# A change to a kernel

A Trainium2 kernel in raw Bass. Each change is traced through the code before it is run; then its result is given, and at the end why.

## The inputs

From the reference program:

~~~python
D_MODEL = 1024
BATCH = 1
SEQ = 1024
DEPTH = 1
CHUNK = 64
HEAD_DIM = 64
SB_HEADS = D_MODEL // 4 // HEAD_DIM
SB_WIDTH = SB_HEADS * HEAD_DIM
SB_BLOCK = 128
LRU_WIDTH = D_MODEL // 2
LRU_BLOCKS = 8
LRU_BLOCK_DIM = LRU_WIDTH // LRU_BLOCKS
LRU_C = 8.0
CONV_WIDTH = 4
SWA_HEADS = D_MODEL // 4 // HEAD_DIM
SWA_KV_HEADS = 2
SWA_GROUP = SWA_HEADS // SWA_KV_HEADS
SWA_WIDTH = SWA_HEADS * HEAD_DIM
SWA_KV_WIDTH = SWA_KV_HEADS * HEAD_DIM
WINDOW = 128
WINDOW_CHUNKS = WINDOW // CHUNK
REL_BUCKETS = 32
REL_MAX_DIST = 128
D_MIX = SB_WIDTH + LRU_WIDTH + SWA_WIDTH
D_IN = 3 * SB_WIDTH + 2 * LRU_WIDTH + SWA_WIDTH + 2 * SWA_KV_WIDTH
D_FF = 4 * D_MODEL
EPS = 1e-6
NEG_INF = -1e30
kernel_name = "hymba_style_sb_rglru_swa_encoder"
_drawn_inputs = setup_inputs
def setup_inputs(seed: int = 0) -> dict:
    key = jax.random.key(seed)
    ks = jax.random.split(key, 20)
    f32 = jnp.float32
    L = DEPTH
    def nrm(k, shape, scale):
        return jax.random.normal(k, shape, f32) * scale
    def gain(k, shape):
        return 1.0 + 0.05 * jax.random.normal(k, shape, f32)
    a0 = jax.random.uniform(ks[10], (L, LRU_WIDTH), f32, 0.9, 0.999)
    return {
        "x": jax.random.normal(ks[0], (BATCH, SEQ, D_MODEL), f32),
        "g_pre_mix": gain(ks[1], (L, D_MODEL)),
        "w_in": nrm(ks[2], (L, D_MODEL, D_IN), D_MODEL ** -0.5),
        "conv_w": nrm(ks[3], (L, CONV_WIDTH, LRU_WIDTH), CONV_WIDTH ** -0.5),
        "conv_b": nrm(ks[4], (L, LRU_WIDTH), 0.01),
        "lru_wa": nrm(ks[5], (L, LRU_BLOCKS, LRU_BLOCK_DIM, LRU_BLOCK_DIM), LRU_BLOCK_DIM ** -0.5),
        "lru_ba": nrm(ks[6], (L, LRU_WIDTH), 0.01),
        "lru_wx": nrm(ks[7], (L, LRU_BLOCKS, LRU_BLOCK_DIM, LRU_BLOCK_DIM), LRU_BLOCK_DIM ** -0.5),
        "lru_bx": nrm(ks[8], (L, LRU_WIDTH), 0.01),
        "lru_lambda": jnp.log(a0) - jnp.log1p(-a0),
        "swa_sinks": nrm(ks[9], (L, SWA_HEADS), 0.5),
        "rel_bias": nrm(ks[11], (REL_BUCKETS, SWA_HEADS), 0.5),
        "g_group": gain(ks[12], (L, D_MIX)),
        "w_out": nrm(ks[13], (L, D_MIX, D_MODEL), D_MIX ** -0.5),
        "g_post_mix": gain(ks[14], (L, D_MODEL)),
        "g_pre_mlp": gain(ks[15], (L, D_MODEL)),
        "w_ff_in": nrm(ks[16], (L, D_MODEL, D_FF), D_MODEL ** -0.5),
        "w_ff_out": nrm(ks[17], (L, D_FF, D_MODEL), D_FF ** -0.5),
        "g_post_mlp": gain(ks[18], (L, D_MODEL)),
    }
def setup_inputs(seed=0):
    import zlib
    import numpy as np
    out = dict(_drawn_inputs(seed))
    spreads = {}
    factors = {'lru_ba': 41.591, 'lru_bx': 29.392, 'swa_sinks': 200.0}
    for name, (base, spread) in spreads.items():
        noise = np.random.default_rng([zlib.crc32(name.encode()), seed]).standard_normal(out[name].shape)
        drawn = base * np.exp(spread * noise) if base else spread * noise
        out[name] = __import__('jax').numpy.asarray(drawn.astype(out[name].dtype))
    for name, factor in factors.items():
        out[name] = (out[name] * factor).astype(out[name].dtype)
    return out
~~~

## The kernel

This version passes the check below. Parts that the changes do not touch are left out, as marked.

~~~python
import math
from contextlib import ExitStack
import numpy as np
import concourse.bass as bass
from concourse import mybir
F32 = mybir.dt.float32
F32R = mybir.dt.float32r
U32 = mybir.dt.uint32
ALU = mybir.AluOpType
ACT = mybir.ActivationFunctionType
AX_X = mybir.AxisListType.X
P = 128
BANK = 512
S = 1024
D = 1024
HEAD = 64
CHUNK = 64
DFF = 4 * D
LRU_TILES = 4
EPS = 1e-6
NEG_INF = -1e30
SIGN = 0x80000000
LRU_C = 8.0
CONV_WIDTH = 4
SCALE = 1.0 / math.sqrt(HEAD)
GELU_C = 2.0 * math.sqrt(2.0 / math.pi)
TOK = S // P
KD = D // P
HALVES = S // BANK
GRANULE = 256
IN_COLS = [768, 1024, 1280, 1536, 0, 256, 512, 1792, 2048]
N_IN = len(IN_COLS)
OUT_K = 4
N_OUT = 4
FILL_BANKS = 13
FF_STEP = 512
N_STEPS = DFF // FF_STEP
G0 = N_IN + N_OUT
REL_BUCKETS = 32
REL_SPAN = 3 * CHUNK - 1
def bucket_onehot():
    starts = [0, 1, 2, 3, 4, 5, 6, 7, 8, 12, 16, 23, 32, 46, 64, 91]
    table = np.zeros((REL_BUCKETS, REL_SPAN + 1), np.float32)
    for m in range(REL_SPAN):
        rel = m - (2 * CHUNK - 1)
        bucket = sum(abs(rel) >= s for s in starts) - 1
        table[bucket + (REL_BUCKETS // 2 if rel > 0 else 0), m] = 1.0
    return table
def encoder_layer(nc, x, g_pre_mix, w_in, conv_w, conv_b, lru_wa, lru_ba, lru_wx, lru_bx,
                  lru_lambda, swa_sinks, rel_bias, g_group, w_out, g_post_mix, g_pre_mlp,
                  w_ff_in, w_ff_out, g_post_mlp, onehot, out):
    h_dram = nc.dram_tensor("h_spill", [S, D], F32, kind="Internal").ap()
    rel_dram = nc.dram_tensor("rel_row", [4, REL_SPAN + 1], F32, kind="Internal").ap()
    with ExitStack() as ctx:
        K = 1024
        base = (nc.sbuf_base + 31) // 32 * 32
        ACT_AT, W_AT, STAGE_AT, Y_AT, X_AT, WORK_AT, CONST_AT = (
# ... lines 58 to 60 left out
        def at(name, shape, offset, dt=F32):
            return nc.alloc_sbuf_tensor_at(name, shape, dt, offset=offset)
        def const(name, width):
            t = at(name, [P, width], cursor[0])
            cursor[0] += (4 * width + 31) // 32 * 32
            return t
        def sem(name):
            return ctx.enter_context(nc.semaphore(name))
# ... lines 69 to 72 left out
        cvshift = at("cvshift", [P, TOK, P], ACT_AT + 12 * K)
        sb_e = at("sb_e", [P, 2, 2, BANK], ACT_AT + 16 * K)
        sb_l = at("sb_l", [P, 2, 2, BANK], ACT_AT + 24 * K)
        sb_w = at("sb_w", [P, 2, 2, BANK], ACT_AT + 32 * K)
        sb_carry = at("sb_carry", [P, 2, BANK], X_AT + 32 * K)
        neg_tri = at("neg_tri", [P, P], X_AT + 36 * K)
        neg_ones = at("neg_ones", [P, P], X_AT + 36 * K + 512)
# ... lines 80 to 103 left out
        conv_w_c = const("conv_w_c", CONV_WIDTH * LRU_TILES)
        conv_b_c = const("conv_b_c", LRU_TILES)
        ba_c = const("ba_c", LRU_TILES)
        bx_c = const("bx_c", LRU_TILES)
        lam_c = const("lam_c", LRU_TILES)
        lam_t = const("lam_t", LRU_TILES)
        decay_c = const("decay_c", LRU_TILES)
        neg_decay_c = const("neg_decay_c", LRU_TILES)
        sink_c = const("sink_c", 4)
        rel_c = const("rel_c", 4)
        eps_c = const("eps_c", 1)
        sumsq = const("sumsq", TOK)
        var = const("var", 3 * TOK)
        ln_var = const("ln_var", 3 * TOK)
        rs0 = const("rs0", 3 * TOK)
        rs_t = const("rs_t", 3 * TOK)
        rstd = const("rstd", 3 * TOK)
        m_row = const("m_row", 2 * TOK)
        sink_e = const("sink_e", 2 * TOK)
        den = const("den", 2 * TOK)
        assert cursor[0] <= nc.sbuf_top
        gate_w = work[:, 5, :].rearrange("p (m c f) -> p m c f", m=2, c=LRU_TILES)
        onehot_c = work[0:REL_BUCKETS, 0, 0:REL_SPAN + 1]
        rel_row = work[0:4, 1, 0:REL_SPAN + 1]
        flip = work[0:CHUNK, 3, 0:P]
        rel_slide = work[0:CHUNK, 2, 0:4 * P].rearrange("p (h k) -> p h k", h=4)
        ps = ctx.enter_context(nc.psum_tensor("ps", [P, 8, BANK], F32))
        x_loaded = [sem(f"x_loaded{i}") for i in range(2)]
        gain_loaded, consts_loaded = sem("gain_loaded"), sem("consts_loaded")
        stage_loaded = [sem(f"stage_loaded{i}") for i in range(2)]
        w_hi_ready, w_lo_ready = sem("w_hi_ready"), sem("w_lo_ready")
        tables_ready, flip_ready = sem("tables_ready"), sem("flip_ready")
        gate_w_zero, gate_w_loaded = sem("gate_w_zero"), sem("gate_w_loaded")
        rel_summed, rel_copied, rel_stored, rel_back = (
            sem("rel_summed"), sem("rel_copied"), sem("rel_stored"), sem("rel_back"))
        band_ready, band_copied = sem("band_ready"), sem("band_copied")
        lam_abs, lam_ln, lam_done = sem("lam_abs"), sem("lam_ln"), sem("lam_done")
        sumsq_ready, rs0_ready, rstd_ready = (
            sem("sumsq_ready"), sem("rs0_ready"), sem("rstd_ready"))
        rs_spread, rs_row_ready, eps_ready = (
            sem("rs_spread"), sem("rs_row_ready"), sem("eps_ready"))
        xt_ready, u_hi_ready, u_lo_ready = (
            sem("xt_ready"), sem("u_hi_ready"), sem("u_lo_ready"))
        proj_ready, proj_copied = sem("proj_ready"), sem("proj_copied")
        conv_ready, gates_ready, gate_sig = (
            sem("conv_ready"), sem("gates_ready"), sem("gate_sig"))
        gelu_poly, gelu_sig, gelu_used = sem("gelu_poly"), sem("gelu_sig"), sem("gelu_used")
        decay_ready, one_minus, root_ready, lru_done = (
            sem("decay_ready"), sem("one_minus"), sem("root_ready"), sem("lru_done"))
        v_turned, v_copied, cv_shifted = sem("v_turned"), sem("v_copied"), sem("cv_shifted")
        win_scores, win_max, win_exp, win_probs = (
            sem("win_scores"), sem("win_max"), sem("win_exp"), sem("win_probs"))
        win_turned, win_pt, win_out, win_copied = (
            sem("win_turned"), sem("win_pt"), sem("win_out"), sem("win_copied"))
        z_ready, z_abs, sp_ln, log_raw, log_masked = (
# ... lines 159 to 179 left out
        def proj_tile(g, n):
            if g < 4:
                return xr[:, 2 * g + n, :]
            if g < 8:
                return y[:, 2 * (g - 4) + n, :]
            return xr[:, 8 + n, :]
# ... lines 186 to 192 left out
        def w_slot(t, slot, kind):
            v = t[:, slot, :]
            return (v.rearrange("p (k n) -> p k n", k=KD) if kind == "in"
                    else v.rearrange("p (k n) -> p k n", k=OUT_K))
        TILE_SETS = ((0, 1), (2, 3), (4, 5), (6,), (7,))
        N_SETS = len(TILE_SETS)
        GROUPS = ((2, 3, 4, 5), (6, 7), (0, 1))
        Y0 = 6 * TOK
        def banks_out(n):
            return TOK * (n if n <= 2 else 2 * n - 2)
        def tile_copied(g, n):
            return 4 * g + 3 + n
        def slot_free(eng, g, q=None, m=None):
            if q is None:
                if 2 <= g < N_IN + 2:
                    eng.wait_ge(proj_ready, 4 * (g - 1))
                elif g >= N_IN + 2:
                    eng.wait_ge(y_ready, banks_out(g - 1 - N_IN))
            elif m == 1:
                eng.wait_ge(y_ready, Y0 + 16 * q)
            elif m < 4:
                eng.wait_ge(hid_ready, 8 * q + 4 * (m - 1))
            else:
                eng.wait_ge(y_ready, Y0 + 16 * q + 8)
        SB = [(p, half, j, max(0, P * j - BANK * half))
              for p in range(2) for half in range(HALVES)
              for j in reversed(range(4 * (half + 1)))]
        def first_of_chain(s):
            return s == 0 or SB[s][:2] != SB[s - 1][:2]
        def last_of_chain(s):
            return s == len(SB) - 1 or SB[s][:2] != SB[s + 1][:2]
        def chain_of(s):
            return 2 * SB[s][0] + SB[s][1]
        def diagonal(s):
            return SB[s][2] * P >= SB[s][1] * BANK
        def masked(eng, s, raw, on_diagonal):
            if diagonal(s):
                eng.wait_ge(on_diagonal, sum(diagonal(r) for r in range(s + 1)))
            else:
                eng.wait_ge(raw, s + 1)
        def carries(s):
            return sum(not last_of_chain(r) for r in range(s + 1))
        def adds(s):
            return sum(not first_of_chain(r) for r in range(s + 1))
        FILL = [([], []) for _ in SB]
        FILL_FROM = 4
        N_EARLY = 0
        k = 0
        for s in range(FILL_FROM, len(SB)):
            for slot in range(2):
                for _ in range(2 if slot == 0 or s % 3 else 1):
                    if slot and k == 0 or N_EARLY == FILL_BANKS:
                        break
                    FILL[s][slot].append((N_EARLY, k))
                    k = (k + 1) % OUT_K
                    if k == 0:
                        N_EARLY += 1
                        break
        assert k == 0
        def bank_out(n):
            return 5 if n < N_EARLY else 4 + n % 4
        def early(s):
            return sum(k == OUT_K - 1 for slots in FILL[:s] for slot in slots for _, k in slot)
        MIX_STEPS = (8, 10)
        SPLIT_STEP = next((s for s in range(len(SB)) if early(s) >= TOK), len(SB))
        @block.sync
        def _(sp):
            def half_granule(dst, src, piece, slot):
                if not (isinstance(piece, int) and piece < 2):
                    sp.wait_ge(w_lo_ready, piece - 1)
                sp.dma_start(dst, src).then_inc(stage_loaded[slot], 16)
            def load_in(g, w, col):
                for s in range(2):
                    half_granule(stage[:, s, :].rearrange("p (k n) -> p k n", k=4),
                                 w[BANK * s:BANK * (s + 1), bass.ds(col, GRANULE)]
                                 .rearrange("(k p) n -> p k n", p=P), 2 * g + s, s)
            def load_out(g, w, rows, col):
                for s in range(2):
                    half_granule(stage[:, s, :].rearrange("p (k n) -> p k n", k=2),
                                 w[bass.ds(rows[s], 2 * P), col:col + BANK]
                                 .rearrange("(k p) n -> p k n", p=P), 2 * g + s, s)
            for half in range(2):
                for i in range(4 * half, 4 * half + 4):
                    sp.dma_start(y[:, i, :], x[0, P * i:P * (i + 1), :])\
                        .then_inc(x_loaded[half], 16)
                load_in(half, w_in[0], IN_COLS[half])
            sp.dma_start(onehot_c, onehot).then_inc(consts_loaded, 16)
            sp.dma_start(rel_c[0:REL_BUCKETS, :], rel_bias).then_inc(consts_loaded, 16)
            with nc.allow_non_contiguous_dma(reason="small vectors of one element a partition"):
                for dst, src in ((g_pre_mlp_c, g_pre_mlp), (g_group_c, g_group)):
                    sp.dma_start(dst[:, :], src[0].rearrange("(k p) -> p k", p=P))\
                        .then_inc(consts_loaded, 16)
                for dst, src in ((conv_b_c, conv_b), (ba_c, lru_ba), (bx_c, lru_bx),
                                 (lam_c, lru_lambda)):
                    sp.dma_start(dst[:, :], src[0].rearrange("(c p) -> p c", p=P))\
                        .then_inc(consts_loaded, 16)
                sp.dma_start(conv_w_c[:, :].rearrange("p (w c) -> p w c", w=CONV_WIDTH),
                              conv_w[0].rearrange("w (c p) -> p w c", p=P))\
                    .then_inc(consts_loaded, 16)
            sp.dma_start(sink_c[:, :], swa_sinks.partition_broadcast(P))\
                .then_inc(consts_loaded, 16)
            sp.wait_ge(gate_w_zero, 1)
            for m, w in enumerate((lru_wa, lru_wx)):
                for blk in range(2 * LRU_TILES):
                    r = HEAD * (blk % 2)
                    sp.dma_start(gate_w[r:r + HEAD, m, blk // 2, r:r + HEAD], w[0, blk])\
                        .then_inc(gate_w_loaded, 16)
            for g in range(2, N_IN):
                load_in(g, w_in[0], IN_COLS[g])
                if g == 2:
                    sp.wait_ge(rel_copied, 1)
                    sp.dma_start(rel_dram, rel_row).then_inc(rel_stored, 16)
# ... lines 305 to 347 left out
        N_CONST_LOADS = 10
# ... lines 349 to 351 left out
            def after(ins):
                n[0] += 1
                ins.then_inc(pool_step, 1)
                pool.wait_ge(pool_step, n[0])
# ... lines 356 to 377 left out
            def sum_squares(grp, tiles):
                pool.wait_ge(grp_sq, sum(len(x) for x in GROUPS[:grp + 1]))
                while len(tiles) > 1:
                    for a, b in zip(tiles[0::2], tiles[1::2]):
                        ins = nc.gpsimd.tensor_tensor(a, a, b, ALU.add)
                        if len(tiles) > 2:
                            after(ins)
                    tiles = tiles[0::2]
                ins.then_inc(sq_summed, 1)
# ... lines 387 to 392 left out
            def keep_before(t):
                return nc.gpsimd.affine_select(out=t, in_=t, compare_op=ALU.is_gt, fill=0.0,
                                               base=0, pattern=[[0, 2], [1, P]],
                                               channel_multiplier=-1)
            def weights_mask(s):
                if diagonal(s):
                    b, c0 = s % 2, SB[s][3]
                    pool.wait_ge(w_raw, s + 1)
                    keep_before(sb_w[:, b, :, c0:c0 + P]).then_inc(w_masked, 1)
# ... lines 402 to 404 left out
                    keep_before(sb_l[:, s % 2, :, c0:c0 + P]).then_inc(log_masked, 1)
                if s:
                    weights_mask(s - 1)
                if s == 1:
                    sum_squares(1, [work[:, 4, :], work[:, 5, :]])
            weights_mask(len(SB) - 1)
            sum_squares(2, [work[:, 4, :], work[:, 5, :]])
            pool.wait_ge(rows_loaded, 16)
            for i in range(TOK - 1):
                pool.wait_ge(y_added, banks_out(3) + 2 * (i + 1))
                nc.gpsimd.tensor_tensor(y_gained[:, i, :], y[:, i, :], work[:, 4, :], ALU.mult)\
                    .then_inc(y_gain_done, 1)
            pool.wait_ge(rows_loaded, 32)
            pool.wait_ge(hid_ready, 8 * N_STEPS)
            for i in range(TOK - 1):
                pool.wait_ge(y_added, Y0 + 16 * (N_STEPS - 1) + 8 + i + 1)
                nc.gpsimd.tensor_tensor(out_gained[:, i, :], y[:, i, :], work[:, 4, :], ALU.mult)\
                    .then_inc(out_gain_done, 1)
        @block.tensor
        def _(pe):
            def three_passes(dst, stat, mov, first, last):
                nc.tensor.matmul(dst, stat[0], mov[0], start=first, stop=False)
                nc.tensor.matmul(dst, stat[0], mov[1], start=False, stop=False)
                return nc.tensor.matmul(dst, stat[1], mov[0], start=False, stop=last)
            def turn_inputs(first, half, ks=range(KD)):
                for k in ks:
                    t = KD * half + k
                    if k == 0 and first == 0:
                        pe.wait_ge(x_loaded[half], 64)
                    elif k == 0:
                        pe.wait_ge(h_ready, 4 * (half + 1))
                    if t >= 4:
                        pe.wait_ge(u_lo_ready, first + t - 3)
                    elif first:
                        pe.wait_ge(y_added, Y0 - 3 + t)
                    for i in range(4):
                        mm = nc.tensor.transpose(ps[:, 4 + t % 4, P * i:P * (i + 1)],
                                                 y[:, 4 * half + i, P * k:P * (k + 1)], ident[:, :])
                    mm.then_inc(xt_ready, 1)
            def feature_major(slot, n, half, last_inc, first=None, g=None):
                whi, wlo = w_slot(w_hi, slot, "in"), w_slot(w_lo, slot, "in")
                for k in range(KD):
                    if first is not None:
                        pe.wait_ge(u_lo_ready, first + KD * half + k + 1)
                        if k % 4 == 0:
                            pe.wait_ge(w_lo_ready, 2 * g + k // 4 + 1)
                    cols = slice(P * n, P * (n + 1))
                    toks = slice(BANK * half, BANK * (half + 1))
                    mm = three_passes(ps[:, 2 * n + half, :],
                                      (whi[:, k, cols], wlo[:, k, cols]),
                                      (act_hi[:, k, toks], act_lo[:, k, toks]),
                                      k == 0, k == KD - 1)
                mm.then_inc(last_inc, 1)
            def first_granule(first, g, inc):
                turn_inputs(first, 0)
                feature_major(g % 2, 0, 0, inc, first, g)
                turn_inputs(first, 1, range(4))
                feature_major(g % 2, 1, 0, inc)
                turn_inputs(first, 1, range(4, KD))
                feature_major(g % 2, 0, 1, inc, first, g)
                pe.wait_ge(rstd_ready, 1 if first == 0 else 2 + N_SETS)
                if first == 0:
                    pe.wait_ge(tables_ready, 1)
                for i in range(TOK):
# ... lines 469 to 472 left out
                feature_major(g % 2, 1, 1, inc)
            def token_major(slot, a_hi, a_lo, s, ks, bank, first=0, last=OUT_K - 1):
                whi, wlo = w_slot(w_hi, slot, "out"), w_slot(w_lo, slot, "out")
                for k in ks:
                    toks = slice(P * s, P * (s + 1))
                    mm = three_passes(ps[:, bank, :],
                                      (a_hi[:, k, toks], a_lo[:, k, toks]),
                                      (whi[:, k, :], wlo[:, k, :]), k == first, k == last)
                return mm
            pe.wait_ge(flip_ready, 1)
            def gates(c):
# ... lines 484 to 489 left out
                for m in range(2):
                    for half in range(HALVES):
                        mm = nc.tensor.matmul(ps[:, 4 + 2 * m + half, :], gate_w[:, m, c, :],
                                              work[:, 0, BANK * half:BANK * (half + 1)],
                                              start=True, stop=True)
                mm.then_inc(gates_ready, 1)
# ... lines 496 to 512 left out
            def group_sums(grp, bank, squares):
                pe.wait_ge(sq_summed, grp + 1)
                for i in range(TOK):
                    mm = nc.tensor.matmul(ps[:, bank, i:i + 1], squares[:, P * i:P * (i + 1)],
                                          ones[:, :], start=i == 0, stop=True,
                                          skip_group_check=True)
                mm.then_inc(grp_sum, 1)
# ... lines 520 to 532 left out
            def window_scores(h):
                kv, qt = h // 2, cq_t[h % 2]
                rows = slice(HEAD * kv, HEAD * (kv + 1))
                b = 2 * (h % 2)
                if h == 0:
# ... lines 538 to 550 left out
            def window_turn(h):
                pe.wait_ge(win_probs, h + 1)
                if h == 0:
                    pe.wait_ge(v_copied, 6)
                if h >= 1:
                    pe.wait_ge(win_pt, h)
                for i in range(TOK):
                    mm = nc.tensor.transpose(ps[:, 4 + i // 4, P * (i % 4):P * (i % 4 + 1)],
                                             swa_p[:, h % 2, i, :], ident[:, :])
                mm.then_inc(win_turned, 1)
# ... lines 561 to 577 left out
            def scores(s):
# ... lines 579 to 583 left out
                for a in range(2):
                    rows = slice(HEAD * a, HEAD * (a + 1))
                    mm = nc.tensor.matmul(ps[:, 2 * (s % 2) + a, c0:],
                                          sk_t[p][rows, P * j:P * (j + 1)],
                                          sq_t[p][rows, BANK * half + c0:BANK * (half + 1)],
                                          start=True, stop=False, skip_group_check=True)
                mm.then_inc(z_ready, 1)
# ... lines 591 to 602 left out
            def exponents(s):
                c0 = SB[s][3]
                masked(pe, s, log_raw, log_masked)
                if adds(s):
                    pe.wait_ge(carry_added, adds(s))
                for a in range(2):
                    mm = nc.tensor.matmul(ps[:, 2 * (s % 2) + a, c0:], neg_tri[:, :],
                                          sb_l[:, s % 2, a, c0:], start=False, stop=True,
                                          skip_group_check=True)
                mm.then_inc(expo_ready, 1)
            def carry(s):
                c0 = SB[s][3]
                if adds(s):
                    pe.wait_ge(carry_copied, adds(s))
                elif s == 0:
                    pe.wait_ge(win_copied, 2)
                for a in range(2):
                    mm = nc.tensor.matmul(ps[:, 6 + a, c0:], neg_ones[:, :],
                                          sb_l[:, s % 2, a, c0:], start=first_of_chain(s),
                                          stop=True, skip_group_check=True)
                mm.then_inc(carry_ready, 1)
# ... lines 624 to 638 left out
            def recurrent_out(n, ks=range(OUT_K)):
                g, s = divmod(n, TOK)
                if s == 0 and ks[0] == 0:
                    pe.wait_ge(w_lo_ready, 2 * (N_IN + g + 1))
                if ks[0]:
# ... lines 644 to 678 left out
            for g in range(2, N_OUT):
                slot = (N_IN + g) % 2
                pe.wait_ge(w_lo_ready, 2 * (N_IN + g + 1))
                for s in range(TOK):
# ... lines 683 to 685 left out
                    for i, k in enumerate((2, 0)):
                        pe.wait_ge(mix_lo, 6 + 2 * i)
                        pe.wait_ge(y_added, n + i - 3)
                        token_major(slot, act_hi, act_lo, s, (k, k + 1), bank_out(n + i),
                                    first=k, last=k + 1).then_inc(y_ready, 1)
                    if g == 2 and s == 0:
                        group_sums(2, 0, work[:, 4, :])
            def mlp_step(q, first):
                for a in range(2):
                    g = G0 + 4 * q + a
                    if first and a == 0:
                        first_granule(2 * KD, G0, hid_ready)
                        continue
# ... lines 699 to 707 left out
                    def bank_free(s):
                        pe.wait_ge(y_added, Y0 + 16 * q + 8 * c + s - 3)
# ... lines 710 to 727 left out
        def _(act):
            n_step = [0]
            def after(ins):
                n_step[0] += 1
                ins.then_inc(act_step, 1)
                act.wait_ge(act_step, n_step[0])
            def split_hi(g, slot, q=None, m=None):
                slot_free(act, g, q, m)
                for s in range(2):
                    act.wait_ge(stage_loaded[s], 16 * (g + 1))
                    nc.scalar.copy(w_hi[:, slot, 1024 * s:1024 * (s + 1)], stage[:, s, :])\
                        .then_inc(w_hi_ready, 1)
            n_squares = [0]
            def squares(i, junk):
                if n_squares[0]:
                    act.wait_ge(sumsq_ready, n_squares[0])
                n_squares[0] += 1
                nc.scalar.activation(junk, y[:, i, :], ACT.Square,
                                     accum_out=sumsq[:, i:i + 1]).then_inc(sumsq_ready, 1)
            def first_rsqrt(cols, used):
                act.wait_ge(sumsq_ready, n_squares[0])
                if used:
                    act.wait_ge(rs0_ready, used)
                    act.wait_ge(rstd_ready, used)
                after(nc.scalar.activation(ln_var[:, cols], sumsq[:, cols], ACT.Ln,
                                           scale=1.0 / D, bias=eps_c[:, :]))
                nc.scalar.activation(rs0[:, cols], ln_var[:, cols], ACT.Exp, scale=-0.5)\
                    .then_inc(rs0_ready, 1)
            def spread_copy():
                act.wait_ge(rs_spread, spread_copy.n)
                nc.scalar.copy(rs_row[:, :], ps[:, 6:8, :].rearrange("p b n -> p (b n)"))\
                    .then_inc(rs_row_ready, 1)
                spread_copy.n += 1
            spread_copy.n = 1
            def group_rsqrt(grp):
                cols = slice(TOK * grp, TOK * (grp + 1))
                act.wait_ge(grp_var, grp + 1)
                after(nc.scalar.activation(ln_var[:, cols], var[:, cols], ACT.Ln))
                nc.scalar.activation(rs0[:, cols], ln_var[:, cols], ACT.Exp, scale=-0.5)\
                    .then_inc(grp_rs0, 1)
            def round_inputs(first, half, gain, ks=range(KD)):
                for k in ks:
                    t = first + KD * half + k
                    act.wait_ge(xt_ready, t + 1)
                    nc.scalar.activation(act_hi[:, k, BANK * half:BANK * (half + 1)],
                                         ps[:, 4 + t % 4, :], ACT.Copy, scale=gain[:, k:k + 1])\
                        .then_inc(u_hi_ready, 1)
            with nc.allow_non_contiguous_dma(reason="one element a partition"):
                act.dma_start(g_pre_mix_c[:, :], g_pre_mix[0].rearrange("(k p) -> p k", p=P))\
                    .then_inc(gain_loaded, 16)
            nc.scalar.preload_act_table_set("natural_log_exp_and_others")
            act.wait_ge(gain_loaded, 16)
            round_inputs(0, 0, g_pre_mix_c)
            split_hi(0, 0)
            act.wait_ge(eps_ready, 1)
            for i in range(4):
                squares(i, work[:, 4, :])
            act.wait_ge(x_loaded[1], 64)
            for i in range(4, TOK):
                squares(i, work[:, 4, :])
            first_rsqrt(slice(0, TOK), 0)
            act.wait_ge(lam_abs, 1)
            after(nc.scalar.activation(lam_t[:, :], lam_t[:, :], ACT.Exp))
            nc.scalar.activation(lam_t[:, :], lam_t[:, :], ACT.Ln, bias=1.0).then_inc(lam_ln, 1)
            round_inputs(0, 1, g_pre_mix_c)
            spread_copy()
            split_hi(1, 1)
            def recurrent(c):
                a, b, cc, dd, poly = (work[:, 0, :], xr[:, c, :], work[:, 1, :], work[:, 2, :],
                                      work[:, 4, :])
                act.wait_ge(gates_ready, c + 1)
                nc.scalar.activation(b, ps[:, 4:6, :], ACT.Sigmoid,
                                     bias=ba_c[:, c:c + 1]).then_inc(gate_sig, 1)
                if c:
                    act.wait_ge(lru_done, c)
                else:
                    act.wait_ge(band_copied, 1)
                    act.wait_ge(lam_done, 1)
                nc.scalar.activation(cc, ps[:, 6:8, :], ACT.Sigmoid,
                                     bias=bx_c[:, c:c + 1]).then_inc(gate_sig, 1)
                act.wait_ge(gelu_poly, c + 1)
                nc.scalar.activation(poly, poly, ACT.Sigmoid, scale=GELU_C).then_inc(gelu_sig, 1)
                act.wait_ge(gate_sig, 2 * c + 2)
                nc.scalar.activation(dd, b, ACT.Tanh, scale=decay_c[:, c:c + 1])\
                    .then_inc(decay_ready, 1)
# ... lines 813 to 839 left out
            def window_exp(h):
                b = h % 2
                act.wait_ge(win_max, h + 1)
                for i in range(TOK):
                    ins = nc.scalar.activation(swa_p[:, b, i, :], swa_p[:, b, i, :], ACT.Exp,
                                               bias=m_row[:, TOK * b + i:TOK * b + i + 1],
                                               accum_out=den[:, TOK * b + i:TOK * b + i + 1])
                ins.then_inc(win_exp, 1)
                nc.scalar.activation(sink_e[:, TOK * b:TOK * (b + 1)],
                                     m_row[:, TOK * b:TOK * (b + 1)], ACT.Exp,
                                     bias=sink_c[:, h:h + 1]).then_inc(win_exp, 1)
# ... lines 851 to 868 left out
            def weights_exp(s):
                c0 = SB[s][3]
                act.wait_ge(expo_ready, s + 1)
                if s >= 2:
                    act.wait_ge(pv_done, s - 1)
                nc.scalar.activation(sb_w[:, s % 2, :, c0:],
                                     ps[:, 2 * (s % 2):2 * (s % 2) + 2, c0:], ACT.Exp)\
                    .then_inc(w_raw, 1)
            def round_group(k, at_k):
                nc.scalar.activation(act_hi[:, at_k, :], o_t[k], ACT.Copy,
                                     scale=g_group_c[:, k:k + 1]).then_inc(mix_hi, 1)
            def output_copy(s):
                p, half = SB[s][:2]
                act.wait_ge(pv_done, s + 1)
                nc.scalar.copy(o_t[p][:, BANK * half:BANK * (half + 1)], ps[:, 4, :])\
                    .then_inc(o_copied, 1)
            for s in range(len(SB)):
# ... lines 886 to 892 left out
                if not first_of_chain(s):
# ... lines 894 to 897 left out
                    nc.scalar.copy(sb_carry[:, :, c1:], ps[:, 6:8, c1:]).then_inc(carry_copied, 1)
                if s >= 2 and last_of_chain(s - 2):
                    output_copy(s - 2)
                if s == 1:
# ... lines 902 to 923 left out
            for j, tiles in enumerate(TILE_SETS):
                act.wait_ge(y_added, banks_out(3) + 2 * (tiles[-1] + 1))
                for i in tiles:
                    squares(i, work[:, 5, :])
                first_rsqrt(slice(tiles[0], tiles[-1] + 1), 1)
            act.wait_ge(y_ready, Y0)
            for half, ks, tiles in ((0, range(4), (0, 1)), (0, range(4, KD), (2, 3)),
                                    (1, range(4), (4, 5, 6, 7)), (1, range(4, KD), ())):
                round_inputs(2 * KD, half, g_pre_mlp_c, ks)
                for i in tiles:
                    act.wait_ge(h_ready, i + 1)
                    squares(i, work[:, 5, :])
                if tiles and tiles[-1] == TOK - 1:
                    first_rsqrt(slice(0, TOK), 1 + N_SETS)
            spread_copy()
            def hidden(q, n):
                act.wait_ge(hid_relu, 4 * q + n + 1)
                act.wait_ge(y_ready, Y0 + 16 * q)
                nc.scalar.activation(f_hi[:, n, :], relu[:, n % 2, :], ACT.Square)\
                    .then_inc(hid_hi, 1)
            def mlp_step(q, last):
                g = G0 + 4 * q
                split_hi(g + 1, (G0 + 1) % 2, q, 1)
                hidden(q, 0)
                hidden(q, 1)
                split_hi(g + 2, G0 % 2, q, 2)
                hidden(q, 2)
                hidden(q, 3)
                split_hi(g + 3, (G0 + 1) % 2, q, 3)
                if not last:
                    split_hi(g + 4, G0 % 2, q, 4)
# ... lines 955 to 959 left out
            for j, tiles in enumerate(TILE_SETS):
                act.wait_ge(y_added, Y0 + 16 * (N_STEPS - 1) + 8 + tiles[-1] + 1)
                for i in tiles:
                    squares(i, work[:, 5, :])
                first_rsqrt(slice(tiles[0], tiles[-1] + 1), 2 + N_SETS)
        @block.vector
        def _(dve):
            n_step = [0]
            def after(ins):
                n_step[0] += 1
                ins.then_inc(dve_step, 1)
                dve.wait_ge(dve_step, n_step[0])
            def split_lo(g, slot):
                for s in range(2):
                    dve.wait_ge(w_hi_ready, 2 * g + s + 1)
                    cols = slice(1024 * s, 1024 * (s + 1))
                    nc.vector.tensor_tensor(w_lo[:, slot, cols], stage[:, s, :],
                                            w_hi[:, slot, cols].bitcast(F32), ALU.subtract)\
                        .then_inc(w_lo_ready, 1)
            def newton(cols):
                v, r0, t, r = var[:, cols], rs0[:, cols], rs_t[:, cols], rstd[:, cols]
                after(nc.vector.tensor_tensor(t, r0, r0, ALU.mult))
                after(nc.vector.tensor_tensor(t, t, v, ALU.mult))
                after(nc.vector.tensor_scalar(t, t, -0.5, 1.5, ALU.mult, ALU.add))
                return nc.vector.tensor_tensor(r, r0, t, ALU.mult)
            def rsqrt(cols, ready):
                dve.wait_ge(rs0_ready, ready)
                after(nc.vector.tensor_scalar(var[:, cols], sumsq[:, cols], 1.0 / D, EPS,
                                              ALU.mult, ALU.add))
                newton(cols).then_inc(rstd_ready, 1)
                dve.wait_ge(rstd_ready, ready)
            def group_variance(grp, bank):
                cols = slice(TOK * grp, TOK * (grp + 1))
                dve.wait_ge(grp_sum, grp + 1)
                nc.vector.tensor_scalar(var[:, cols], ps[:, bank, 0:TOK],
                                        1.0 / (P * len(GROUPS[grp])), EPS, ALU.mult, ALU.add)\
                    .then_inc(grp_var, 1)
            def group_rsqrt(grp):
                dve.wait_ge(grp_rs0, grp + 1)
                after(newton(slice(TOK * grp, TOK * (grp + 1))))
            def rest_inputs(first, half, gain, ks=range(KD)):
                for k in ks:
                    t = first + KD * half + k
                    dve.wait_ge(u_hi_ready, t + 1)
                    toks = slice(BANK * half, BANK * (half + 1))
                    nc.vector.scalar_tensor_tensor(
                        out=act_lo[:, k, toks], in0=ps[:, 4 + t % 4, :], scalar=gain[:, k:k + 1],
                        in1=act_hi[:, k, toks].bitcast(F32), op0=ALU.mult, op1=ALU.subtract)\
                        .then_inc(u_lo_ready, 1)
# ... lines 1009 to 1014 left out
            after(nc.vector.tensor_scalar(decay_c[:, :], lam_c[:, :], -1.0, 0.0, ALU.mult, ALU.max))
            rsqrt(slice(0, TOK), 1)
            dve.wait_ge(lam_ln, 1)
            after(nc.vector.tensor_tensor(decay_c[:, :], decay_c[:, :], lam_t[:, :], ALU.add))
# ... lines 1019 to 1031 left out
                def tap(w):
                    return conv_w_c[:, LRU_TILES * w + c:LRU_TILES * w + c + 1]
# ... lines 1034 to 1041 left out
            def recurrent_input(c):
                a, b, cc, dd, e = (work[:, 0, :], xr[:, c, :], work[:, 1, :], work[:, 2, :],
                                   work[:, 3, :])
                dve.wait_ge(gate_sig, 2 * c + 2)
                after(nc.vector.tensor_tensor(cc, cc, a, ALU.mult))
                dve.wait_ge(decay_ready, 2 * c + 2)
                after(nc.vector.tensor_tensor(e, b, b, ALU.mult))
                nc.vector.scalar_tensor_tensor(out=dd, in0=e, scalar=1.0, in1=dd, op0=ALU.add,
                                               op1=ALU.mult).then_inc(one_minus, 1)
            def recurrent_scan(c):
                a, b, cc, dd, poly = (work[:, 0, :], xr[:, c, :], work[:, 1, :], work[:, 2, :],
                                      work[:, 4, :])
                gate = xr[:, 4 + c, :]
                dve.wait_ge(gelu_sig, c + 1)
                nc.vector.tensor_tensor(gate, gate, poly, ALU.mult).then_inc(gelu_used, 1)
                dve.wait_ge(root_ready, c + 1)
                after(nc.vector.tensor_tensor(dd, dd, cc, ALU.mult))
                after(nc.vector.tensor_tensor_scan(a, b, dd, 0.0, ALU.mult, ALU.add))
                dve.wait_ge(gelu_used, c + 1)
                nc.vector.tensor_tensor(gate, gate, a, ALU.mult).then_inc(lru_done, 1)
            def copy_scaled(g, half, n):
                dve.wait_ge(proj_ready, 4 * g + 2 * half + n + 1)
                toks = slice(BANK * half, BANK * (half + 1))
                src = ps[:, 2 * n + half, :]
                scale = SCALE if g in (4, 7) else 1.0
                if g < 7 or g == 8:
                    parts = [(proj_tile(g, n)[:, toks], slice(0, P))]
                else:
                    rows = slice(HEAD * n, HEAD * (n + 1))
                    parts = [(cq_t[0][rows, toks], slice(0, HEAD)),
                             (cq_t[1][rows, toks], slice(HEAD, P))]
                for dst, rows in parts:
                    ins = nc.vector.scalar_tensor_tensor(out=dst, in0=src[rows, :], scalar=scale,
# ... lines 1075 to 1090 left out
            def shift_v():
                dve.wait_ge(v_copied, 6)
                nc.vector.memset(cvshift[0:CHUNK, 0, :], 0.0).then_inc(cv_shifted, 1)
                nc.vector.tensor_copy(cvshift[0:CHUNK, 1:TOK, :], cvtok[CHUNK:P, 0:TOK - 1, :])\
                    .then_inc(cv_shifted, 1)
                nc.vector.tensor_copy(cvshift[CHUNK:P, :, :], cvtok[0:CHUNK, :, :])\
                    .then_inc(cv_shifted, 1)
# ... lines 1098 to 1119 left out
            def window_norm(h):
                b = h % 2
                s = swa_p[:, b]
                d = den[:, TOK * b:TOK * (b + 1)]
                dve.wait_ge(win_exp, 2 * h + 2)
                after(nc.vector.tensor_tensor(d, d, sink_e[:, TOK * b:TOK * (b + 1)], ALU.add))
                after(nc.vector.reciprocal(d, d))
                nc.vector.tensor_tensor(s, s, d.unsqueeze(2).to_broadcast([P, TOK, P]),
                                        ALU.mult).then_inc(win_probs, 1)
            def rest_group(n, k, hi, lo, at_k):
                dve.wait_ge(mix_hi, n + 1)
                nc.vector.scalar_tensor_tensor(
                    out=lo[:, at_k, :], in0=o_t[k], scalar=g_group_c[:, k:k + 1],
                    in1=hi[:, at_k, :].bitcast(F32), op0=ALU.mult, op1=ALU.subtract)\
                    .then_inc(mix_lo, 1)
            def rest_recurrent(k):
                rest_group(k, k + 2, f_hi, f_lo, k)
# ... lines 1137 to 1147 left out
            def minus_abs(s):
                c0 = SB[s][3]
                dve.wait_ge(z_ready, s + 1)
                nc.vector.tensor_scalar(sb_e[:, s % 2, :, c0:].bitcast(U32),
                                        ps[:, 2 * (s % 2):2 * (s % 2) + 2, c0:].bitcast(U32),
                                        SIGN, None, ALU.bitwise_or).then_inc(z_abs, 1)
            def recurrent_row(n):
                g, s = divmod(n, TOK)
                dve.wait_ge(y_ready, n + 1)
                dst = (y_early if s < 4 else y)[:, s, BANK * g:BANK * (g + 1)]
                nc.vector.tensor_scalar(dst, ps[:, bank_out(n), :], rstd[:, s:s + 1], None,
                                        ALU.mult).then_inc(y_added, 1)
# ... lines 1160 to 1202 left out
            def gain_last(gained, row):
                after(nc.vector.tensor_tensor(gained[:, TOK - 1, :], y[:, TOK - 1, :], row,
                                              ALU.mult))
            def norm_set(j, first, gained, gain_done, residual, inc):
                tiles = TILE_SETS[j]
                rsqrt(slice(tiles[0], tiles[-1] + 1), first + j)
                for i in tiles:
                    if i < TOK - 1:
                        dve.wait_ge(gain_done, i + 1)
                    nc.vector.scalar_tensor_tensor(out=y[:, i, :], in0=gained[:, i, :],
                                                   scalar=rstd[:, i:i + 1], in1=residual(i),
                                                   op0=ALU.mult, op1=ALU.add).then_inc(inc, 1)
            def norm_mix(j):
                if j < 3:
                    dve.wait_ge(xb_loaded[j // 2], 64)
                norm_set(j, 2, y_gained, y_gain_done,
                         lambda i: x_again[:, i, :] if i < 4 else work[:, i - 4, :], h_ready)
            def norm_out(j):
                norm_set(j, 3 + N_SETS, out_gained, out_gain_done, lambda i: h_back[:, i, :],
                         out_ready)
            for g in range(2, N_OUT):
                cols = slice(BANK * (g % 2), BANK * (g % 2 + 1))
                for s in range(TOK):
                    for grp in (1, 2):
                        n = banks_out(g) + 2 * s + grp - 1
                        dve.wait_ge(y_ready, n + 1)
                        if grp == 2 or s >= 4:
                            dve.wait_ge(y_added, n)
                        if g == 2 and s == 0 and grp == 2:
                            group_variance(2, 0)
                            group_rsqrt(2)
                        nc.vector.scalar_tensor_tensor(
                            out=y[:, s, cols], in0=ps[:, bank_out(n), :],
                            scalar=rstd[:, TOK * grp + s:TOK * grp + s + 1],
                            in1=(y_early if grp == 1 and s < 4 else y)[:, s, cols],
                            op0=ALU.mult, op1=ALU.add).then_inc(y_added, 1)
                    if g == 3 and s % 2 and s > 1:
                        norm_mix(s // 2 - 1)
                    if g == 3 and s == 0:
                        split_lo(G0, G0 % 2)
                if g == 2:
# ... lines 1244 to 1251 left out
            rest_inputs(2 * KD, 1, g_pre_mlp_c, range(4))
            rsqrt(slice(0, TOK), 2 + N_SETS)
            rest_inputs(2 * KD, 1, g_pre_mlp_c, range(4, KD))
            dve.wait_ge(rs_row_ready, 2)
            dve.wait_ge(h_stored, 16 * TOK)
            def hidden(q, n, start):
                b = n % 2
                dve.wait_ge(hid_ready, 8 * q + 4 * (n // 2) + 3 + n % 2)
                if not (start and n < 2):
                    dve.wait_ge(hid_hi, 4 * q + n - 1)
                    dve.wait_ge(hid_lo, 4 * q + n - 1)
# ... lines 1263 to 1273 left out
            def add_y(q, c, s, start):
                cols = slice(BANK * c, BANK * (c + 1))
                dve.wait_ge(y_ready, Y0 + 16 * q + 8 * c + s + 1)
                if start:
                    nc.vector.tensor_copy(y[:, s, cols], ps[:, 4 + s % 4, :])\
                        .then_inc(y_added, 1)
                else:
                    nc.vector.tensor_tensor(y[:, s, cols], ps[:, 4 + s % 4, :], y[:, s, cols],
                                            ALU.add).then_inc(y_added, 1)
# ... lines 1283 to 1310 left out
INPUTS = ["x", "g_pre_mix", "w_in", "conv_w", "conv_b", "lru_wa", "lru_ba", "lru_wx", "lru_bx",
          "lru_lambda", "swa_sinks", "rel_bias", "g_group", "w_out", "g_post_mix", "g_pre_mlp",
          "w_ff_in", "w_ff_out", "g_post_mlp"]
def kernel(**inputs):
# ... lines 1315 to 1318 left out
    for name in [*INPUTS, "onehot"]:
        a = bucket_onehot() if name == "onehot" else np.ascontiguousarray(inputs[name])
        arrays[f"in_{name}"] = a
        args.append(nc.dram_tensor(f"in_{name}", a.shape, mybir.dt.from_np(a.dtype),
                                   kind="ExternalInput").ap())
    out = nc.dram_tensor("out", (1, S, D), F32, kind="ExternalOutput").ap()
# ... lines 1325 to 1328 left out
~~~

## The check

Each version is built for the chip and then run in the instruction-level simulator with its race detector on. The run must end, and the outputs must be finite and agree with the reference within bounds. A version can fail by a data race, a semaphore race, a deadlock, NaN or inf, wrong values, a read of memory that it has not written, or a refusal by the build. The simulator fills memory that was never written with NaN and refuses most reads of bytes that still belong to an earlier tile.

## Change 1, to the kernel above

~~~diff
--- before.py
+++ after.py
@@ -272,9 +272,11 @@
                                  w[bass.ds(rows[s], 2 * P), col:col + BANK]
                                  .rearrange("(k p) n -> p k n", p=P), 2 * g + s, s)
             for half in range(2):
-                for i in range(4 * half, 4 * half + 4):
-                    sp.dma_start(y[:, i, :], x[0, P * i:P * (i + 1), :])\
-                        .then_inc(x_loaded[half], 16)
+                for c in range(2):
+                    cols = slice(BANK * c, BANK * (c + 1))
+                    sp.dma_start(y[:, 4 * half:4 * half + 4, cols],
+                                 x[0, BANK * half:BANK * (half + 1), cols]
+                                 .rearrange("(i p) d -> p i d", p=P)).then_inc(x_loaded[half], 16)
                 load_in(half, w_in[0], IN_COLS[half])
             sp.dma_start(onehot_c, onehot).then_inc(consts_loaded, 16)
             sp.dma_start(rel_c[0:REL_BUCKETS, :], rel_bias).then_inc(consts_loaded, 16)
@@ -429,8 +431,8 @@
             def turn_inputs(first, half, ks=range(KD)):
                 for k in ks:
                     t = KD * half + k
-                    if k == 0 and first == 0:
-                        pe.wait_ge(x_loaded[half], 64)
+                    if k % 4 == 0 and first == 0:
+                        pe.wait_ge(x_loaded[half], 16 * (k // 4 + 1))
                     elif k == 0:
                         pe.wait_ge(h_ready, 4 * (half + 1))
                     if t >= 4:
@@ -780,9 +782,10 @@
             round_inputs(0, 0, g_pre_mix_c)
             split_hi(0, 0)
             act.wait_ge(eps_ready, 1)
+            act.wait_ge(x_loaded[0], 32)
             for i in range(4):
                 squares(i, work[:, 4, :])
-            act.wait_ge(x_loaded[1], 64)
+            act.wait_ge(x_loaded[1], 32)
             for i in range(4, TOK):
                 squares(i, work[:, 4, :])
             first_rsqrt(slice(0, TOK), 0)
~~~

### Trace

1. The diff, hunk by hunk.
 - Sync load loop: per half, four DMAs of one 128-token tile become two DMAs of four tiles by 512 columns, both adding 16 to `x_loaded[half]`. Buffers: `x`, `y`. The total per half falls from 64 to 32.
 - `turn_inputs` on TensorE: with `first == 0` the wait is at k 0 and k 4, for `16 * (k // 4 + 1)`, which gives 16 and 32. It was one wait for 64 at k 0.
 - ScalarE start: `act.wait_ge(x_loaded[0], 32)` is added before the first four squares, and the wait for 64 on `x_loaded[1]` becomes 32.

2. Shapes and coverage of the new DMAs. For half 0, c 0: destination `y[:, 0:4, 0:512]` is 128 partitions by 4 by 512. The source is `x[0, 0:512, 0:512]`, rearranged `"(i p) d -> p i d"` with p=128, so it is 128 by 4 by 512 too. Row 128*i + p goes to partition p of tile i, which is what the old `x[0, P * i:P * (i + 1), :]` gave. For c 1, cols is 512:1024. For half 1, tiles are 4:8 and rows 512:1024. The four DMAs cover every element of `y` once. The SBUF side takes its partitions from dim 0 and steps only within the row in its later dims. The last dim is contiguous on both sides, 2 KiB, and no dtype is cast, so the sync queue can carry it. No fault of shape or bounds here.

3. Branches of `turn_inputs`. With `first == 0`, k 0 and k 4 enter the first branch. Other k with `first == 0` reach `elif k == 0` and fail it. With `first == 2 * KD`, k 0 falls to `pe.wait_ge(h_ready, 4 * (half + 1))`, as before. The ranges used are `turn_inputs(first, 0)`, then `range(4)` and `range(4, KD)` for half 1. Half 1 therefore meets k 0 in the first call and k 4 in the second; neither wait is skipped.

4. Can a wait exceed its total? Each `x_loaded[half]` reaches 2 * 16 = 32. The printed waits are 16 and 32 on TensorE, 32 on ScalarE for both halves. The old 64 has gone from both printed places. Lines 305 to 347, 349 to 351, 469 to 472 and 1009 to 1014 are left out, and whether any of them waits on `x_loaded` cannot be seen. No hang follows from the printed lines.

5. ScalarE squares. `squares(i, work[:, 4, :])` reads the whole of `y[:, i, :]`. For i 0 to 3 the new wait for 32 requires all increments of both half-0 DMAs, and 32 is the total the semaphore can ever hold, so every byte of tiles 0 to 3 has landed. For i 4 to 7, 32 on `x_loaded[1]` does the same. These waits are sound: only one set of increments, all of them, can meet each.

6. TensorE's wait for 16. The lines are
 `sp.dma_start(y[:, 4 * half:4 * half + 4, cols], ...).then_inc(x_loaded[half], 16)` for c 0 and c 1, and `pe.wait_ge(x_loaded[half], 16 * (k // 4 + 1))`. At half 0, k 0 the wait is for 16, after which the transposes read `y[:, 0..3, 0:128]`, then up to column 512 by k 3. Those columns are written by the c 0 DMA. Question: does a value of 16 imply that the c 0 DMA is complete?

7. What separates the two DMAs on the sync queue? In the loop, c 0 and c 1 are issued one after the other; no `sp.wait_ge` stands between them, and the first `half_granule` wait comes later and only for `piece >= 2`. So both are in flight at once and both add to the same `x_loaded[0]`.

8. Semaphore arithmetic. The Trainium skill's DMA page says each participating engine posts its own +1 when its share has landed, that completion is not FIFO per issuing engine, and that two in-flight DMAs sharing one semaphore can let a wait pass before the earlier has fully landed. Here both access patterns have a slowest dim of 128 partitions, so k = 16 engines each post +1 for each DMA. Suppose engine 15 lags on c 0 while the other fifteen finish c 0, and engine 0 also finishes c 1: 15 + 1 = 16. The wait for 16 passes while engine 15's partitions of `y[:, 0:4, 0:512]` (92 to 95 and 124 to 127 under the 128-partition swizzle) are unwritten or in flight. The transpose at k 0 then reads those bytes. Taken as whole units, c 1's 16 alone could also meet the wait.

9. Does another line order c 0 before the reads? For half 0, k 0 gives t 0, with `t >= 4` false and `first` zero, so no `u_lo_ready` or `y_added` wait applies. Ahead on TensorE stands `pe.wait_ge(flip_ready, 1)`, which by its name concerns a table; its producer is in left-out lines. The first wait for 32 on TensorE comes at k 4, after the four reads. ScalarE's wait for 32 comes after `round_inputs(0, 0, g_pre_mix_c)`, which itself waits for `xt_ready`, and so cannot protect the transposes. For half 1, t 8 at k 0 waits also on `u_lo_ready >= 5`, which concerns half 0 and the rounding chain; it says nothing of `x_loaded[1]`. Nothing printed closes it for either half.

10. Comparison with other shared semaphores. The old code waited for 64 of 64, the full total, where the order of four DMAs does not matter. `stage_loaded[slot]` is awaited at `16 * (g + 1)`, but its next load on a slot is held by `sp.wait_ge(w_lo_ready, piece - 1)`: piece 2 on slot 0 waits for 1, and `w_lo_ready` 1 comes after `split_hi(0, 0)` consumed the first count. So those stages stand one per slot in flight. The new 16 is a partial count with two producers in flight, with no such holder.

11. Other places. The four transposes at each k still write one bank, `4 + t % 4`, and the later guard `pe.wait_ge(u_lo_ready, first + t - 3)` is unchanged. The added ScalarE wait cannot block: the sync queue's loads of half 0 depend on nothing from ScalarE. `load_in(0)` and `load_in(1)` still use pieces 0 to 3, of which 2 and 3 wait for `w_lo_ready` 1 and 2. The half-1 x DMAs are issued before pieces 2 and 3, so `squares` over tiles 4 to 7 still has its data coming. No cycle arises.

12. Weighing. Coverage, totals, branches and legality hold. The one fault is the wait for 16 on `x_loaded[half]`, which increments of either of two unordered DMAs can meet. It exists in the program on every schedule, met at the first transpose of half 0. The unordered read of `y` against the c 0 write follows from the same fault, as a data race, but the ambiguous count comes first, at the wait itself. Forecast: the race detector stops this version with a semaphore race on `x_loaded`.

Verdict before the run: it fails with a semaphore race (chance of passing: 6 in 100).

### Result

The version failed with a semaphore race.

~~~text
SemaphoreRace: PE (I-497) waits for semaphore $100 x_loaded0 >= 16, which can be met by SP (I-107) (incremented it to 16) and also by SP (I-108) (incremented it to 32): on hardware the wait may pass after either.
~~~

## Trying a fix

Step 8 found this fault: TensorE's I-497 is the wait for 16, and I-107 and I-108 on SP are the c 0 and c 1 loads sharing `x_loaded0`. `x_loaded[1]` has the same slip. Each column half of each token half needs its own semaphore.

~~~diff
--- before.py
+++ after.py
@@ -129,5 +129,5 @@
         rel_slide = work[0:CHUNK, 2, 0:4 * P].rearrange("p (h k) -> p h k", h=4)
         ps = ctx.enter_context(nc.psum_tensor("ps", [P, 8, BANK], F32))
-        x_loaded = [sem(f"x_loaded{i}") for i in range(2)]
+        x_loaded = [sem(f"x_loaded{i}") for i in range(4)]
         gain_loaded, consts_loaded = sem("gain_loaded"), sem("consts_loaded")
         stage_loaded = [sem(f"stage_loaded{i}") for i in range(2)]
@@ -277,5 +277,6 @@
                     sp.dma_start(y[:, 4 * half:4 * half + 4, cols],
                                  x[0, BANK * half:BANK * (half + 1), cols]
-                                 .rearrange("(i p) d -> p i d", p=P)).then_inc(x_loaded[half], 16)
+                                 .rearrange("(i p) d -> p i d", p=P))\
+                        .then_inc(x_loaded[2 * half + c], 16)
                 load_in(half, w_in[0], IN_COLS[half])
             sp.dma_start(onehot_c, onehot).then_inc(consts_loaded, 16)
@@ -433,5 +434,5 @@
                     t = KD * half + k
                     if k % 4 == 0 and first == 0:
-                        pe.wait_ge(x_loaded[half], 16 * (k // 4 + 1))
+                        pe.wait_ge(x_loaded[2 * half + k // 4], 16)
                     elif k == 0:
                         pe.wait_ge(h_ready, 4 * (half + 1))
@@ -783,8 +784,10 @@
             split_hi(0, 0)
             act.wait_ge(eps_ready, 1)
-            act.wait_ge(x_loaded[0], 32)
+            act.wait_ge(x_loaded[0], 16)
+            act.wait_ge(x_loaded[1], 16)
             for i in range(4):
                 squares(i, work[:, 4, :])
-            act.wait_ge(x_loaded[1], 32)
+            act.wait_ge(x_loaded[2], 16)
+            act.wait_ge(x_loaded[3], 16)
             for i in range(4, TOK):
                 squares(i, work[:, 4, :])
~~~

Each of the four semaphores now has one DMA, so 16 is its full total and names that DMA alone. TensorE waits at k 0 and k 4 for the columns it transposes next, and ScalarE waits for both column halves before its squares. Two more semaphores are taken, and the full count is not printed. A left-out wait on `x_loaded` would also break, though none is likely. Both risks are small. Chance of passing: 92 in 100.

The patched version passed the check.

The run confirms that, with one load to each semaphore, no wait is ambiguous in the simulator, and that the two added semaphores fit; the patched version was not run on a chip. The patch cures the fault and keeps the split by columns and the early start at k 0. "though none is likely" guessed at left-out lines; as the run ended, none can wait for more than 16. No run tested half 1 apart from half 0. A semaphore for each load was not the only cure: a wait by SP for the first load's 16 before it issues the second load of that half would also order the counts.

## Why change 1 failed

The rule: a wait for a partial count names a transfer only if no other transfer can supply that count. It comes from the message and from the Trainium skill's DMA page, by which transfers in flight that share a semaphore can fill each other's count. Before the change the waits asked for 64 of 64, which no order of the loads could make ambiguous. On hardware the values could be wrong: the page reports stale partitions from such sharing on trn2.

The trace in hindsight. The cause was reached correctly: steps 7 and 8 decided it, and step 9 found no other printed line that orders the c 0 write before the transposes.

The result settles the doubt over half 0. Half 1 has the same pattern on `x_loaded[1]`, but the message does not name it. The data race on `y` that step 12 put second was not reported, since the run stopped at the wait; the patched version passed, with each TensorE wait covering its own DMA. Step 4 rested partly on left-out lines, and step 9 took the purpose of `flip_ready` from its name.

To carry over. When a wait asks for less than a semaphore's total, look at each increment that it does not count. That increment is safe when it is ordered after the wait, or after the increments that the wait counts; when it is ordered after neither, the count does not tell which transfer landed.
